# A change to a kernel

A Trainium2 kernel in Tile. Each change is traced through the code before it is run; then its result is given, and at the end why.

## The inputs

From the reference program:

~~~python
D_MODEL = 1024
BATCH = 1
SEQ = 2048
DEPTH = 1
DEC_BATCH = 1
DEC_SEQ = 64
PAST_LEN = 4096
CHUNK = 64
D_MIX = D_MODEL
D_DELTA = D_MIX // 2
D_POOL = D_MIX - D_DELTA
N_DHEADS = 4
HEAD_DIM = D_DELTA // N_DHEADS
D_QKV = 3 * D_DELTA
CONV_W = 4
POOL_WINDOWS = (2, 4, 8, 16)
N_POOL_GROUPS = len(POOL_WINDOWS)
POOL_GROUP = D_POOL // N_POOL_GROUPS
POOL_HIST = max(POOL_WINDOWS) - 1
D_IN = D_QKV + D_DELTA + 2 * N_DHEADS + D_POOL
D_FF = -(-8 * D_MODEL // (3 * 256)) * 256
EPS = 1e-6
kernel_name = "hybrid_gdn_pool_stream_step"
_drawn_inputs = setup_inputs
def setup_inputs(seed: int = 0) -> dict:
    key = jax.random.key(seed)
    ks = jax.random.split(key, 24)
    nrm = lambda k, shape, s: jax.random.normal(k, shape, jnp.float32) * s
    dt = jnp.exp(jax.random.uniform(ks[8], (DEPTH, N_DHEADS), jnp.float32, np.log(1e-3), np.log(0.1)))
    return {
        "x_prompt": nrm(ks[0], (BATCH, SEQ, D_MODEL), 1.0),
        "x_sample": nrm(ks[1], (DEC_BATCH, DEC_SEQ, D_MODEL), 1.0),
        "state_conv": nrm(ks[2], (DEPTH, DEC_BATCH, CONV_W - 1, D_QKV), 1.0),
        "state_delta": nrm(ks[3], (DEPTH, DEC_BATCH, N_DHEADS, HEAD_DIM, HEAD_DIM), 0.3),
        "state_pool": nrm(ks[4], (DEPTH, DEC_BATCH, POOL_HIST, D_POOL), 1.0),
        "norm1_w": 1.0 + nrm(ks[5], (DEPTH, D_MODEL), 0.05),
        "w_in": nrm(ks[6], (DEPTH, D_MODEL, D_IN), D_MODEL ** -0.5),
        "conv_w": nrm(ks[7], (DEPTH, CONV_W, D_QKV), CONV_W ** -0.5),
        "a_log": jnp.log(jax.random.uniform(ks[9], (DEPTH, N_DHEADS), jnp.float32, 1.0, 16.0)),
        "dt_bias": dt + jnp.log(-jnp.expm1(-dt)),
        "onorm_w": 1.0 + nrm(ks[10], (DEPTH, HEAD_DIM), 0.05),
        "pool_w": nrm(ks[11], (DEPTH, N_POOL_GROUPS, POOL_GROUP, POOL_GROUP), POOL_GROUP ** -0.5),
        "pool_scale": 1.0 + nrm(ks[12], (DEPTH, D_POOL), 0.1),
        "w_out": nrm(ks[13], (DEPTH, D_MIX, D_MODEL), D_MIX ** -0.5),
        "norm2_w": 1.0 + nrm(ks[14], (DEPTH, D_MODEL), 0.05),
        "w_gate": nrm(ks[15], (DEPTH, D_MODEL, D_FF), D_MODEL ** -0.5),
        "w_up": nrm(ks[16], (DEPTH, D_MODEL, D_FF), D_MODEL ** -0.5),
        "w_down": nrm(ks[17], (DEPTH, D_FF, D_MODEL), D_FF ** -0.5),
        "normf_w": 1.0 + nrm(ks[18], (D_MODEL,), 0.05),
    }
def setup_inputs(seed=0):
    import zlib
    import numpy as np
    out = dict(_drawn_inputs(seed))
    spreads = {}
    factors = {'onorm_w': 2.68}
    for name, (base, spread) in spreads.items():
        noise = np.random.default_rng([zlib.crc32(name.encode()), seed]).standard_normal(out[name].shape)
        drawn = base * np.exp(spread * noise) if base else spread * noise
        out[name] = __import__('jax').numpy.asarray(drawn.astype(out[name].dtype))
    for name, factor in factors.items():
        out[name] = (out[name] * factor).astype(out[name].dtype)
    return out
~~~

## The kernel

This version passes the check below. Parts that the changes do not touch are left out, as marked.

~~~python
import collections
import heapq
from contextlib import ExitStack
import concourse.bass as bass
import concourse.tile as tile
from concourse import mybir
from concourse._compat import with_exitstack
F16 = mybir.dt.float16
BF16 = mybir.dt.bfloat16
F32 = mybir.dt.float32
F32R = mybir.dt.float32r
AF = mybir.ActivationFunctionType
# ... lines 13 to 15 left out
P = 128
D = 1024
KT = D // P
SEQ = 2048
DEC = 64
NTOK = SEQ + DEC
C = 128
NF = 22
EPS = 1e-6
NH = 4
WIN = (2, 4, 8, 16)
HP = 15
PB = (512, 512, 512, 512)
NB = tuple(n + (DEC if j == 0 else 0) for j, n in enumerate(PB))
T0 = tuple(sum(NB[:j]) for j in range(len(NB)))
NBLK = len(PB)
MB = max(NB)
SO = PB[0] + 3
PSO = PB[0] + HP
# ... lines 35 to 38 left out
PX = PB[0] + 2 * HP + DEC
# ... lines 40 to 47 left out
class Machine:
# ... lines 49 to 51 left out
        self.nc, self.ops, self.seen, self.boost, self.n = nc, [], {}, 0, 0
# ... lines 53 to 56 left out
        self.wire = 0.0
# ... lines 58 to 61 left out
    def span(ap):
        size = mybir.dt.size(ap.dtype)
# ... lines 64 to 66 left out
        if ap.space == DRAM:
            W = t.shape[-1]
# ... lines 69 to 72 left out
        W = pat[0][0]
        row, lo = divmod(off, W)
# ... lines 75 to 81 left out
    def note(self, eng, name, args, kw):
# ... lines 83 to 87 left out
        first = "out" if "out" in kw else 0
# ... lines 89 to 110 left out
    def tile(self, name, tag, bufs, early, behind):
        self.tiles[name] = [tag, False, 0, 0.0, early]
        if behind:
            self.slots.setdefault(tag, [])
            self.later[tag] = bufs
        else:
            self.slots.setdefault(tag, [0.0] * bufs)
        self.queue.setdefault(tag, collections.deque()).append(name)
# ... lines 119 to 139 left out
        ps = any(x.space == PSUM for x in ins + [out])
# ... lines 141 to 248 left out
    def pick(self, ready, t):
        others = sorted(x for x in ready if x[2].kind != "r")
        if others:
            first = others[0]
            held = self.last == "r" and len(others) < len(ready) and t < min(x[2].ready + HOLD[x[0] >= 0] for x in others)
            if held:
                first = min(x for x in ready if x[2].kind == "r")
            ready.remove(first)
            heapq.heapify(ready)
            return first[2]
        return heapq.heappop(ready)[2]
    def run(self, op, t):
        op.start = t
        if op.eng == "tensor":
# ... lines 263 to 265 left out
            elif kind == "r":
                if op.ready <= free:
                    op.start = max(op.ready, free - (0.028 if self.last == "h" else 0.081))
                op.occ, op.lat = op.occ + 0.087, op.lat + 0.087
            elif self.last == "h":
                op.occ, op.lat = op.occ + 0.054, op.lat + 0.054
            else:
                op.occ, op.lat = op.occ + 0.02, op.lat + 0.02
            self.at, self.last = op.start, kind
# ... lines 275 to 281 stand in the diff
                other = "gpsimd" if op.eng == "vector" else "vector"
                more = min(max(self.busy[other] - t, 0.0), op.occ)
                op.occ, op.lat = op.occ + more, op.lat + more
                self.busy[op.eng] = t + op.occ
            self.free[op.eng] = t + op.occ
    def done(self, p, q):
        if p.eng == q.eng and p.eng != "sync":
            return p.start + (0.0 if p.eng == "tensor" else p.lat + self.OWN[p.eng] if id(p) in q.reads else p.occ)
# ... lines 290 to 292 left out
class Engine:
    def __init__(self, machine, eng):
        self.machine, self.eng = machine, eng
    def __getattr__(self, name):
        return lambda *args, **kw: self.machine.note(self.eng, name, args, kw)
class Pool:
    def __init__(self, machine, pool, early=False, behind=False):
        self.machine, self.pool, self.early, self.behind = machine, pool, early, behind
    def tile(self, shape, dtype, tag, name=None, bufs=1):
        t = self.pool.tile(shape, dtype, tag=tag, name=name, bufs=bufs)
        self.machine.tile(t.tensor.name, (id(self.pool), tag), bufs, self.early, self.behind)
        return t
@with_exitstack
def hybrid_kernel(ctx, tc, a, o):
    nc = machine = Machine(tc.nc)
    act = nc.scalar.activation
    tt = nc.vector.tensor_tensor
# ... lines 310 to 315 left out
    def mm(out, lhsT, rhs, start, stop, **kw):
        nc.tensor.matmul(out, lhsT, rhs, start=start, stop=stop, **kw)
        n = 1
        for d in out.shape[1:]:
            n *= d
        cost(n, rhs.dtype)
# ... lines 322 to 325 left out
        def __init__(self, gen, after=0.0, hot=False):
# ... lines 327 to 363 left out
    def pool(name, where=ctx, early=False, behind=False, **kw):
        return Pool(machine, where.enter_context(tc.tile_pool(name=name, bufs=1, **kw)), early, behind)
    cpool, wpool, opool = pool("cpool"), pool("wpool"), pool("opool")
# ... lines 367 to 371 left out
    cp1, gp = pool("cp1", p1, True), pool("gp", p1, True)
    x2d = dpool.tile([KT, P, NTOK], F32, tag="x2d", name="x2d")
    wpd = dpool.tile([KT, P, 512], F32, tag="wpd", name="wpd")
    od = dpool.tile([KT, P, PB[-2]], F32, tag="od", name="od")
    wsd = {"win": dpool.tile([21, 2, P, 1024], F32, tag="wnd", name="wnd"),
           "wout": dpool.tile([KT, 2, P, 1024], F32, tag="wod", name="wod")}
    gsd = {nm: dpool.tile([NF, P, 1024], F32, tag=f"g{nm}", name=f"g{nm}") for nm in KEEP}
    hpd = dpool.tile([NB2, 7, 4, P, N2], F32, tag="hpd", name="hpd")
    def psmm(name):
        if banks:
            banks.append(banks.pop(0))
        tag, n = banks[-1] if banks else ("mm", PSM)
        return psp.tile([P, 512], F32, tag=tag, name=name, bufs=n)
    psg = psmm
    def bank(i, name):
# ... lines 387 to 400 stand in the diff
    nc.vector.memset(onec, 1.0)
    qeps = cpool.tile([P, 1], F32, tag="qeps", name="qeps")
# ... lines 403 to 408 stand in the diff
        win = [("win", m) for m in range(21)]
        at = 5 + 4 * OUT_AFTER
        if j < NBLK - 1:
            plan += win[:at] + ([("wout", m) for m in range(KT)] if j else []) + win[at:]
        else:
            plan += win[:9] + win[17:] + win[9:17]
    plan += [("wout", m, i) for i in range(2) for m in range(KT)]
# ... lines 416 to 428 left out
    for op in order:
        if op[0] == "gu":
            plan.append(("gu", op[2]))
        else:
            plan += [("dn", m, *groups[op[2]]) for m in range(KT)] * len(halves(*op[1:])) if plain(*op[1:]) else [
                ("ds", m, *groups[op[2]]) for m in range(KT // 2)]
# ... lines 435 to 438 left out
    def wtiles(nm, second=False):
# ... lines 440 to 446 left out
    def prep():
        key = plan[state["at"]]
        state["at"] += 1
        if key in stored and key[0] != "gu":
            parts = []
            for i in range(2):
                t = wtiles(f"p{i}")[1]()
                nc.sync.dma_start(out=flat(t), in_=wsd[key[0]][key[1], i])
                parts.append(t)
        elif key[0] in ("win", "wout"):
            parts = []
            for i in range(2):
                raw, t = (f() for f in wtiles(f"p{i}"))
                src = a[key[0]][key[1]][:, 512 * i : 512 * i + 512]
                nc.sync.dma_start(out=raw, in_=wpd[key[1]] if key[0] == "wout" and i else src)
                if key == ("win", 0):
                    r3, h3, l3 = (x.rearrange("p (k c) -> p k c", c=P) for x in (raw, t[:, 0], t[:, 1]))
                    nc.gpsimd.memset(l3[:, :, 64:].bitcast(F32), 0.0)
                    nc.scalar.copy(l3[:, :, :64], r3[:, :, :64])
                    nc.scalar.copy(h3[:, :, :64], r3[:, :, :64])
                    tt(h3[:, :, 64:], r3[:, :, 64:], l3[:, :, :64].bitcast(F32), ALU.subtract)
                else:
                    wsplit(t, raw)
                parts.append(t)
            if len(key) == 2:
                due.append((key, [(wsd[key[0]][key[1], i], t) for i, t in enumerate(parts)]))
        elif key[0] == "dn":
            _, m, f0, G = key
            raw, parts = (f() for f in wtiles("d", m % 2 == 0))
            nc.sync.dma_start(out=raw[:, : G * P], in_=a["wd"][m][:, f0 * P : (f0 + G) * P])
            wsplit(parts, raw, G * P, nc.vector)
        elif key[0] == "ds":
            parts = prep_down(*key[1:])
        else:
            parts = prep_strassen(key)
        ready.append((key, parts))
        while due and due[0][0] != key:
            k, done = due.pop(0)
            for dst, t in done:
                nc.sync.dma_start(out=dst, in_=flat(t))
            stored.add(k)
# ... lines 488 to 503 left out
        for nm, src in (("11", "11"), ("S1", "21"), ("22", "22"), ("12", "12")):
            get(nm, src)
        for nm in ("S3", "S2", "S4"):
# ... lines 507 to 512 left out
        for i, nm in enumerate(FW):
# ... lines 514 to 517 left out
    def prep_down(m, f0, G):
# ... lines 519 to 530 left out
        for i, (nms, raw) in enumerate(((("11", "12"), top), (("S3", "S1"), s31), (("S2", "S4"), s24), (("22",), low[:, right]))):
            part = wtiles(f"d{nms[0]}", i % 2 == 1)[1]()
# ... lines 533 to 541 left out
    def weights(*key):
        weights_ahead()
        k, hl = ready.pop(0)
        assert k == key, (k, key)
        return hl
    def dense(ps, w, acts, lo, n, at=lambda k: (k // 4, k % 4), first=True, last=True):
# ... lines 548 to 555 left out
        ps = psg(nm)[:, :N2]
# ... lines 557 to 562 left out
    def split(dst, sl, src):
        nc.scalar.copy(dst[:, 0, sl], src)
        tt(dst[:, 1, sl], src, dst[:, 0, sl].bitcast(F32), ALU.subtract)
    class Block:
        def __init__(self, j):
# ... lines 568 to 570 left out
            self.kept = j == NBLK - 2
            self.nch = self.PB // C
            self.subs = S0 if self.dec else ((0, self.NB),)
            def segs(sample):
                if not self.dec:
                    return [(0, 0, self.PB, 0)]
                cut = S0[1][0]
                return [(0, 0, cut, 0), (1, 0, self.PB - cut, cut), (1, self.PB - cut, DEC, sample)]
            self.segs, self.psegs = segs(SO), segs(PSO)
            self.YW = SO + DEC if self.dec else self.PB
            self.PW = HP + (PSO + DEC if self.dec else self.PB)
    def stream_x(src, nm, t0, tag="xs"):
# ... lines 583 to 587 left out
    def rstd_pe(tag, r, src, subs, pool, ttag, tbufs):
        for lo, n in subs:
            rs = r[:, lo : lo + n]
            ps = psg(f"rp{tag}{lo}")
            for k in range(KT):
                sq = pool.tile([P, n], F32, tag=ttag, name=f"sq{k}{tag}{lo}", bufs=tbufs)
                act(sq[:, :n], src(k, lo, n), AF.Square)
                mm(ps[:, :n], ones, sq[:, :n], start=k == 0, stop=k == KT - 1)
# ... lines 596 to 601 stand in the diff
            for k in range(KT):
                x = src(k, lo, n)
                if k == 0:
                    act(rs, x, AF.Square)
                else:
                    sq = pool.tile([P, n], F32, tag=ttag, name=f"sq{k}{tag}{lo}", bufs=tbufs)
                    act(sq[:, :n], x, AF.Square)
                    eng.tensor_tensor(out=rs, in0=rs, in1=sq[:, :n], op=ALU.add)
# ... lines 610 to 616 stand in the diff
        nc.scalar.copy(four[:, :, 0, sl], src)
        tt(four[:, :, 1, sl], src, four[:, :, 0, sl].bitcast(F32), ALU.subtract)
    from_x0 = lambda k, lo, n: x0[k // 4][:, k % 4, lo : lo + n]
    def norm_stats(B):
        if B.j == 1:
            B.r = wpool.tile([P, 512], F32, tag="xc", name="rn1", bufs=XBUFS["xc"])
        else:
            B.r = cpool.tile([P, TB2], F32, tag="r", name=f"rn{B.j}")
        if B.j == 0:
            for _ in rstd_pe("n1_0", B.r, from_x0, S0, gp, "ext", 4):
                pass
        else:
            Chain(rstd(f"n1_{B.j}", B.r, stream_x(a["xT"], "xa", B.t0), [(0, B.NB)], gp, "ext", 4, nc.gpsimd))
    def norm_apply(B):
        hh = [bp.tile([P, 4, 2, MB], F32R, tag=f"h{i}", name=f"h{i}_{B.j}") for i in range(2)]
        B.h = [(k, hh[k // 4][:, k % 4]) for k in range(KT)]
        src = stream_x(a["xT"], "xb", B.t0)
        machine.boost = BOOST
        for lo, n in S0 if B.j == 0 else [(0, B.NB)]:
            sl = slice(lo, lo + n)
            for k in range(KT):
                w, h = n1w[:, k : k + 1], B.h[k][1]
                if B.j == 0:
                    t = from_x0(k, lo, n)
                    act(h[:, 0, sl], t, AF.Copy, scale=w)
                    stt(h[:, 1, sl], t, w, h[:, 0, sl].bitcast(F32), ALU.mult, ALU.subtract)
                else:
# ... lines 644 to 653 stand in the diff
            lo = B.subs[p][0] + b
            tt(dst, pp[p][:, b : b + n], B.r[:, lo : lo + n], ALU.mult)
        else:
            nc.scalar.copy(dst, pp[p][:, b : b + n])
    def project(B, *ms):
        ws = [weights("win", m) for m in ms]
        out = [[bank("ok"[i], f"pp{m}_{i}") if m == B.j == 0 else psmm(f"pp{B.j}_{m}_{lo}")
                for i, (lo, n) in enumerate(B.subs)] for m in ms]
        for ks in (range(4), range(4, KT)) if len(ms) > 1 else (range(KT),):
            for m, w, pss in zip(ms, ws, out):
# ... lines 664 to 667 left out
        return out if len(ms) > 1 else out[0]
    def one_k(B, m, w, ps, k, sl):
        t, c = B.h[k][1], slice(k % 4 * P, k % 4 * P + P)
        if m:
            for q, (wi, ai) in enumerate(((0, 0), (0, 1), (1, 0))):
                mm(ps, w[:, wi, c], t[:, ai, sl], start=k == 0 and q == 0, stop=k == KT - 1 and q == 2)
        else:
            cross = (ps, w[:, 1, c], t[:, 1, sl], False, False)
            both = (ps, w[:, 0, c], t[:, 0, sl], k == 0, k == KT - 1)
            for x in (both, cross) if k == 0 else (cross, both):
                mm(*x)
    B = Block(0)
# ... lines 680 to 685 left out
    for nm, w in CONSTS:
# ... lines 687 to 694 left out
    schist = names["sconv"].rearrange("p (m t) -> p m t", t=3)
    sphist = names["spool"].rearrange("p (m t) -> p m t", t=HP)
# ... lines 697 to 708 left out
    negm = cp1.tile([P, P], BF16, tag="negm", name="negm")
    nc.vector.tensor_copy(negm, lm_f[:, 7])
    negm2 = cp1.tile([P, P], BF16, tag="negm2", name="negm2")
    nc.vector.tensor_copy(negm2, lm_f[:, 7])
    nc.vector.memset(negm2[:DEC, DEC:], -1e30)
    id16 = cp1.tile([P, P], F16, tag="id16", name="id16")
    nc.vector.tensor_copy(id16, ident)
    idbf = cp1.tile([P, P], BF16, tag="idbf", name="idbf")
    nc.vector.tensor_copy(idbf, ident)
    chist = cp1.tile([P, 12, 3], F32, tag="chist", name="chist")
    nc.vector.memset(chist, 0.0)
    phist = cp1.tile([P, 4, HP], F32, tag="phist", name="phist")
    nc.vector.memset(phist, 0.0)
    Sp = cp1.tile([P, NH, P], F32, tag="Sp", name="Sp")
    nc.vector.memset(Sp, 0.0)
    def bc(t, nch, n):
        return t.unsqueeze(1).to_broadcast([t.shape[0], nch, n])
    fronts = []
    seqs = []
    class Front:
        def __init__(self, tag, B, h, Yqk, Yvz, c0):
            self.tag, self.B, self.h, self.Yqk, self.Yvz, self.c0 = tag, B, h, Yqk, Yvz, c0
            self.off = c0 * C
# ... lines 732 to 734 left out
        def ps(self, name):
            return bank(self.i % NLEV, name)
        def before(self, n, what):
            return lambda: self.i < n or getattr(fronts[self.i - n], what)
        def chunk(self, i, c):
            Y, r = (self.Yqk, i) if i < 2 else (self.Yvz, 0)
            return Y[:, r, self.off + c * C : self.off + (c + 1) * C]
        def e(self, t):
# ... lines 743 to 768 stand in the diff
            gt = lambda shape, dt, t, bufs, n="": gp.tile(shape, dt, tag=t, name=f"{t.split('_')[0]}{n}_{tag}", bufs=bufs)
            slot = self.i % NLEV
            lev = lambda dt, t, n="", shape=[P, 2, C], bufs=1: gt(shape, dt, f"{t}_{slot}", bufs, n)
            yield self.before(NOUT, "used")
            kn = self.kn = gt([P, 3, 2], F32, "kn", NOUT + 1)
            ktl = self.ktl = gt([P, 2, P], F32, "ktl", NOUT)
# ... lines 775 to 781 left out
            act(kn[:, 2], kn[:, 2], AF.Ln, bias=epsc)
            act(kn[:, 0], kn[:, 2], AF.Exp, scale=0.5)
            act(kn[:, 1], kn[:, 2], AF.Exp, scale=-1.0)
            tt(kn[:, 1], kn[:, 1], self.e(1), ALU.mult)
            ts(kn[:, 2], kn[:, 1], -1.0, None, ALU.mult)
# ... lines 787 to 793 stand in the diff
            n = DEC if self.h is None else C
# ... lines 795 to 806 stand in the diff
            ps = self.ps(f"gr_{tag}")
            for c in range(2):
                ck = slice(self.off + c * C, self.off + (c + 1) * C)
                mm(ps[:, c * 2 * C : (c + 1) * 2 * C], chunk(1, c), self.Yqk[:, :, ck], start=True, stop=True)
            v = ps.rearrange("p (c t n) -> p c t n", t=2, n=C)
            for c in range(2):
                stt(U[:, c], v[:, c, 1, :], kn[:, 1, c : c + 1], U[:, c], ALU.mult, ALU.mult)
            tt(Gam, v[:, :, 0, :], Gam, ALU.mult)
# ... lines 815 to 817 left out
            for l in range(nlev):
                Um = lev(F16, "Um", l, bufs=2)
                nc.gpsimd.tensor_tensor(out=Um, in0=U, in1=bc(lmask[:, l], 2, C), op=ALU.mult)
                new = TV32 if l == nlev - 1 else lev(F16, f"TV{l % 2}", l, [P, 2, 2, C])
                py = self.ps(f"py{l}_{tag}")
                for c in range(2):
                    mm(py[:, c * C : (c + 1) * C], Um[:, c], id16 if l == 0 else TV[:, 0, c], start=True, stop=True)
                if l == 0:
                    idb = bc(id16, 2, C)
                    tt(new[:, 0], idb, two(py), ALU.subtract)
                    nc.gpsimd.tensor_tensor(out=new[:, 1], in0=idb, in1=Um, op=ALU.subtract)
                else:
                    Yt = lev(F16, "Yt", l)
                    nc.scalar.copy(Yt, two(py))
                    yield LAT_A
                    pt = self.ps(f"pt{l}_{tag}")
                    for c in range(2):
                        mm(pt[:, c * C : (c + 1) * C], TV[:, 1, c], Yt[:, c], start=True, stop=True)
                    for c in range(2):
                        mm(pt[:, (c + 2) * C : (c + 3) * C], Yt[:, c], TV[:, 1, c], start=True, stop=True)
                    tt(new, TV, pt.rearrange("p (t c n) -> p t c n", t=2, n=C), ALU.subtract)
# ... lines 839 to 844 left out
            for c in range(2):
                mm(pf[:, c * C : (c + 1) * C], U[:, c], T[:, c], start=True, stop=True)
            tt(F, F, two(pf), ALU.subtract)
            yield LAT_F
            px = self.ps(f"px0_{tag}")
            for c in range(2):
                mm(px[:, c * C : (c + 1) * C], F[:, c], V[:, c], start=True, stop=True)
            tt(T, V, two(px), ALU.add)
            yield LAT_D
            yield self.before(NX, "used")
            X = self.X = gt([P, 2, C], F32, "X", NX)
            px = self.ps(f"px1_{tag}")
            for c in range(2):
                mm(px[:, c * C : (c + 1) * C], F[:, c], T[:, c], start=True, stop=True)
            tt(X, V, two(px), ALU.add)
            self.levels = True
            ptr2 = self.ps(f"ptv_{tag}")
            vtk = self.vtk = gt([P, 2, P], F32, "vtk", NX)
# ... lines 863 to 868 left out
    class Head:
        def __init__(self, tag, B, h, Yqk, Yvz):
            self.tag, self.B, self.h, self.Yqk, self.Yvz = tag, B, h, Yqk, Yvz
            self.prior, self.done = seqs[-1] if seqs else None, False
            seqs.append(self)
            self.f = [Front(f"{tag}{i}", B, h, Yqk, Yvz, 2 * i) for i in range(1 if h is None else 2)]
            for i, f in enumerate(self.f):
                Chain(f.all(), LAT_SILU + 0.5 * i, True)
            Chain(self.all(), LAT_SILU, True)
        def norm(self, W, po, qsq):
            osq = gp.tile([P, 512], F32, tag="osq", name=f"osq_{self.tag}", bufs=2)
            act(osq[:, :W], po[:, :W], AF.Square)
# ... lines 881 to 887 stand in the diff
            nc.gpsimd.tensor_tensor(out=osq[:, :W], in0=osq[:, :W], in1=self.Yvz[:, 1, :W], op=ALU.mult)
            return osq
        def squares(self, W):
            qsq = gp.tile([P, 512], F32, tag="osq", name=f"qsq_{self.tag}", bufs=2)
            act(qsq[:, :W], self.Yqk[:, 0, :W], AF.Square, scale=P * EPS**0.5)
            return qsq
        def all(self):
            yield lambda: (self.prior is None or self.prior.done) and self.f[0].done
            yield from self.sample() if self.h is None else self.prompt()
            self.done = True
        def prompt(self):
# ... lines 899 to 902 left out
            for f in self.f:
                yield lambda: f.done
                for c in range(2):
                    pk = bank("k", f"pk{c}_{f.tag}")
                    mm(pk[:, :P], f.chunk(1, c), S, start=True, stop=True)
                    rhs = gp.tile([P, P], F32, tag="rhs", name=f"rhs{c}_{f.tag}", bufs=2)
                    stt(rhs, pk[:, :P], f.e(0)[:, c : c + 1], f.vtk[:, c, :], ALU.mult, ALU.subtract)
                    yield LAT_D
                    mm(pk[:, P : 2 * P], f.X[:, c], rhs, start=True, stop=True)
                    vn = gp.tile([P, P], F32, tag="vn", name=f"vn{c}_{f.tag}", bufs=2)
                    act(vn, pk[:, P : 2 * P], AF.Copy, scale=f.kn[:, 2, c : c + 1])
                    yield LAT_D
                    osl = slice((f.c0 + c) * C, (f.c0 + c + 1) * C)
                    mm(pk[:, 2 * P : 3 * P], f.ktl[:, c, :], vn, start=True, stop=True)
                    mm(po[:, osl], S, f.Qd[:, c, :], start=True, stop=False)
                    mm(po[:, osl], vn, f.QKG[:, c], start=False, stop=True)
# ... lines 919 to 921 left out
            osq = yield from self.norm(512, po, qsq)
# ... lines 923 to 927 left out
        def sample(self):
# ... lines 929 to 932 left out
            vnm = gp.tile([P, PX], F32, tag="ext", name=f"vnm_{tag}", bufs=4)[:, :512].rearrange(
                "p (c i n) -> p c i n", i=2, n=P)
# ... lines 935 to 958 left out
            osq = yield from self.norm(2 * C, po, qsq)
            split4(self.B.o4, slice(PB[0], MB), osq[:, : 2 * C].rearrange("p (h n) -> p h n", n=DEC))
    def rows(B, pab):
# ... lines 962 to 984 left out
        for lo, n in chunks:
            nc.vector.tensor_tensor_scan(Rt[0:4, lo : lo + n], ones[0:4, :n], Rt[0:4, lo : lo + n], 0.0,
                                         ALU.mult, ALU.add)
        for c, (lo, n) in enumerate(chunks):
# ... lines 989 to 994 left out
        for c, (lo, n) in enumerate(chunks):
            mm(pc[:n, c * 12 : c * 12 + 12], Rt[:, lo : lo + n], sel12, start=True, stop=True)
        act(EC[:, :nch, :], pc[:, : 12 * nch].rearrange("p (c t) -> p c t", t=12), AF.Exp)
        if B.dec:
            ECs = B.ECs = cp1.tile([P, 3, 2], F32, tag="ECs", name="ECs")
            for i in range(2):
                t = slice(i * DEC, (i + 1) * DEC)
                act(ECs[t], pc[t, 12 * nch : 12 * nch + 12].rearrange("p (t c i) -> p t c i", t=3, i=2)[:, :, :, i], AF.Exp)
            YW += DEC
        nc.vector.tensor_copy(Ghl[0:32, :YW], Rt[0:32, :YW])
        tt(Ghl[32:64, :YW], Rt[0:32, :YW], Ghl[0:32, :YW].bitcast(F32), ALU.subtract)
    stash = [wpool.tile([P, 512], F32, tag="xc", name=f"st{i}", bufs=XBUFS["xc"]).rearrange("p (i n) -> p i n", i=2) for i in range(2)]
    def silu(Yt, nm):
        E = gp.tile([P, SO + P], F32, tag="w2", name=f"E{nm}", bufs=2)[:, : Yt.shape[1]]
        act(E, Yt, AF.Exp, scale=-1.0)
        act(E, E, AF.Ln, bias=onec)
        act(E, E, AF.Exp, scale=-1.0)
        tt(Yt, Yt, E, ALU.mult)
    def head_project(B, h, first=None):
        j = B.j
        if len(heads) >= NY:
            drain(lambda: heads[-NY].done)
        Yqk = gp.tile([P, 2, 512], F32, tag="Yqk", name=f"Yqk{j}_{h}", bufs=NY)
        Yvz = gp.tile([P, 2, 512], F32, tag="Yvz", name=f"Yvz{j}_{h}", bufs=NY)
        Yi = [Yqk[:, 0], Yqk[:, 1], Yvz[:, 0], Yvz[:, 1]]
        hs = slice(h * DEC, (h + 1) * DEC)
        Si = [stash[i // 2][:, i % 2, hs] for i in range(4)]
        for i in range(3):
            m = 4 * i + h
            ext = gp.tile([P, PX], F32, tag="ext", name=f"ext{j}_{m}", bufs=4)
            nc.gpsimd.tensor_copy(ext[:, 0:3], chist[:, m, :])
            if B.dec:
                nc.gpsimd.tensor_copy(ext[:, SO : SO + 3], schist[:, m, :])
            pp = first if first and i == 0 else project(B, 1 + 4 * h + i)
            for p, b, n, dst in B.segs:
# ... lines 1030 to 1036 stand in the diff
                    stt(y, ext[:, lo + t : lo + t + n], convw[:, m, t : t + 1], y, ALU.mult, ALU.add)
        pp = project(B, 4 + 4 * h)
        for p, b, n, dst in B.segs:
            evict(B, Yi[3][:, dst : dst + n] if dst < B.PB else Si[3], pp, p, b, n)
        for i, Yt in enumerate(Yi):
            silu(Yt, f"{i}_{j}_{h}")
        out = [Head(f"p{j}_{h}_", B, h, Yqk, Yvz)]
        if B.dec and h == NH - 1:
# ... lines 1045 to 1048 left out
    def pool_group(B, g, pp):
        j, PW, win = B.j, B.PW, WIN[g]
        pe = gp.tile([P, PX], F32, tag="ext", name=f"pe{j}_{g}", bufs=4)
        nc.gpsimd.tensor_copy(pe[:, 0:HP], phist[:, g, :])
        if B.dec:
            nc.gpsimd.tensor_copy(pe[:, PSO : PSO + HP], sphist[:, g, :])
        for p, b, n, dst in B.psegs:
# ... lines 1056 to 1062 stand in the diff
            lo = 2 * step - 1
            nc.gpsimd.tensor_tensor(out=nx[:, lo:PW], in0=cur[:, lo:PW], in1=cur[:, lo - step : PW - step],
                                    op=ALU.add)
            cur, step = nx, 2 * step
        dd = gp.tile([P, PX], F32, tag="pw", name=f"pd{j}_{g}", bufs=2)
        stt(dd[:, HP:PW], cur[:, HP:PW], 1.0 / win, pe[:, HP:PW], ALU.mult, ALU.subtract)
        if j == 0:
            tt(dd[:, HP : HP + 16], cur[:, HP : HP + 16], pcnt[:, g, :], ALU.mult)
            tt(dd[:, HP : HP + 16], dd[:, HP : HP + 16], pe[:, HP : HP + 16], ALU.subtract)
        yield 8.0
        if B.kept:
            nc.sync.dma_start(out=od[4 + g], in_=dd[:, HP:PW])
            return
        yield lambda: B.o is not None
        for s0, sn, dst in [(0, B.PB, 0)] + ([(B.PB, DEC, PSO)] if B.dec else []):
            split(B.o[4 + g], slice(s0, s0 + sn), dd[:, HP + dst : HP + dst + sn])
    def fold_pool():
        for g in range(4):
            ts(poolw[:, g, :], poolw[:, g, :], psc[:, g : g + 1], None, ALU.mult)
            for i in range(2):
# ... lines 1083 to 1088 left out
                mm(ps, poolw[:, g, :], t, start=True, stop=True)
                nc.scalar.copy(t, ps)
                nc.sync.dma_start(out=wpd[sl, :, g * P : (g + 1) * P].rearrange("m p c -> p m c"), in_=t3)
                yield LAT_APPLY
    def new_o(B, pool=None, tag="op", bufs=2):
        four = [(pool or opool).tile([P, 4, 2, MB], F32R, tag=tag or f"h{k}", name=f"op{k}_{B.j}", bufs=bufs) for k in range(2)]
        B.o, B.o4 = [four[k // 4][:, k % 4] for k in range(KT)], four[0]
    def pools(B):
        for gs in ((0,), (1,), (2,), (3,)) if B.dec else ((0,), (1,), (2, 3)):
            pps = project(B, *(17 + g for g in gs))
            for g, pp in zip(gs, pps if len(gs) > 1 else (pps,)):
# ... lines 1100 to 1113 stand in the diff
                    tt(x, ps[:, :n], x, ALU.add)
                    nc.sync.dma_start(out=x2d[m, :, B.t0 + lo : B.t0 + lo + n], in_=x)
    def stats2(b, pool, tag, tbufs):
        r = cpool.tile([P, TB2], F32, tag="r", name=f"r{b}")
        src = stream_x(x2d, f"xd{b}_", TB2 * b)
        yield from rstd(f"n2_{b}", r, src, SUBS2, pool, tag, tbufs, nc.gpsimd)
# ... lines 1120 to 1129 left out
        for k in range(4):
# ... lines 1131 to 1133 left out
            gt(out=t3, in0=b22, in1=b12, op=ALU.subtract)
# ... lines 1135 to 1138 left out
            gt(out=b12, in0=b12, in1=b11, op=ALU.subtract)
# ... lines 1140 to 1143 left out
            gt(out=t2, in0=b22, in1=b12, op=ALU.subtract)
# ... lines 1145 to 1155 left out
    for j in range(NBLK):
        first = None
        if j:
            pab, first = project(B, 0, 1)
        else:
            pab = project(B, 0)
        machine.boost = HOT_ROWS
        rows(B, pab)
        machine.boost = 0
        blocks.append(B)
        nxt = Block(j + 1) if j + 1 < NBLK else None
        B.heads, B.pools = [], []
# ... lines 1168 to 1187 left out
        if nxt is not None:
            pools(B)
            norm_apply(nxt)
        prev, B = B, (nxt if nxt is not None else B)
    hq = {}
    def load_h(b, names):
        for nm in names:
            for k in range(4):
# ... lines 1196 to 1201 left out
                nc.scalar.copy(t[:, 0], raw)
                (nc.gpsimd if b and k in HPOOL else nc.vector).tensor_tensor(
                    out=t[:, 1], in0=raw, in1=t[:, 0].bitcast(F32), op=ALU.subtract)
# ... lines 1205 to 1208 left out
    machine.boost = BOOST
# ... lines 1210 to 1213 left out
    machine.boost = 0
    out_proj(last_prev)
    stats0.wait()
    hA = [bp.tile([P, 6, 2, N2], F32R, tag=f"h{i}", name=f"hA{i}") for i in range(2)]
    for i in range(12):
        hq.setdefault(FH[i // 4], []).append(hA[i // 6][:, i % 6])
    Chain(load_h(0, FH[:3]))
# ... lines 1221 to 1227 stand in the diff
    p1.close()
    f2 = pool("f2", behind=True)
    wq["pool"] = f2
    banks += [("mm", PSM), ("bk", 1), ("mm", PSM), ("bo", 1), ("mm", PSM)] + [(f"b{i}", 1) for i in range(NLEV)]
    for nm in FH[3:]:
# ... lines 1233 to 1236 left out
    def new_y(b):
        ys = [f2.tile([P, 2, N2], F32, tag=f"y{m}", name=f"y{m}_{b}") for m in range(KT)]
# ... lines 1239 to 1241 left out
    def final_norm(b, ys):
        for i in range(2):
            rf = cpool.tile([P, TB2], F32, tag="r", name=f"rf{b}_{i}")
            src = lambda k, *_: ys[k][:, i]
            yield from rstd(f"nf{b}_{i}_", rf, src, [(0, N2)], f2, "t", TB, nc.gpsimd)
            for k in range(KT):
# ... lines 1248 to 1251 left out
        lo = b * TB2 + i * N2
        stt(y, y, nfw[:, k : k + 1], rf[:, :N2], ALU.mult, ALU.mult)
        nc.sync.dma_start(out=o["yT"][k, :, lo : lo + N2], in_=y)
    def last_norm(b, ys, i, done):
        rf = tmp(f"rf{b}_{i}")
        for k in range(KT):
# ... lines 1258 to 1265 left out
        ps = psg(f"rpnf{b}_{i}")[:, :N2]
        mm(ps, ones, rf, start=True, stop=False)
        mm(ps, ones, sq, start=False, stop=True)
        act(rf, ps, AF.Ln, bias=epsc, scale=1.0 / D)
        act(rf, rf, AF.Exp, scale=-0.5)
# ... lines 1271 to 1277 left out
        machine.boost = HURRY
        what(*args)
        machine.boost = 0
    def by_half(n):
        return [(k, wi, 0) for k in range(n) for wi in (0, 1)] + [(k, 0, 1) for k in range(n)]
    def gate_up(b, f):
# ... lines 1284 to 1286 left out
        def add(ps, nw, nh, first=False):
            for n, (i, wi, ai) in enumerate(by_half(4)):
                mm(ps, w[nw][:, wi, i * P : (i + 1) * P], hq[nh][i][:, ai, :], start=first and n == 0, stop=n == 11,
                   skip_group_check=not first)
# ... lines 1291 to 1337 left out
    def factors(b, f, u, v):
# ... lines 1339 to 1341 left out
        def split(nm, x):
            hi, lo = t[nm]
# ... lines 1344 to 1347 left out
        for nm, x in (("11", u[:, 0]), ("21", v[:, 0]), ("22", v[:, 1])):
# ... lines 1349 to 1353 left out
        for nm, x in (("T1", u[:, 1]), ("T2", t2), ("T3", t3), ("T4", t4)):
            split(nm, x)
        return t
    def down_strassen(b, gi, hs, ys):
        f0, G = groups[gi]
        for m in range(KT // 2):
            w = weights("ds", m, f0, G)
            x, y, z = (psmm(f"d{i}{b}_{gi}_{m}")[:, :N2] for i in "xyz")
            for ps, nw, nh, j, i in ((x, "11", "11", 0, 0), (y, "S1", "T1", 1, 1), (z, "12", "21", 0, 0), (x, "S2", "T2", 0, 1),
                                     (y, "S4", "22", 0, 1), (x, "S3", "T3", 1, 1), (x, "22", "T4", 1, 0)):
                first = nw in ("11", "S1", "12")
# ... lines 1365 to 1381 left out
    for op in order:
        b = op[1]
        if op[0] == "gu":
# ... lines 1385 to 1390 left out
            if b in SDOWN:
                gi = max(g for g, (f0, G) in enumerate(groups) if f0 <= f)
                if plain(b, gi):
                    if f == groups[gi][0] or f == groups[gi][0] + 2:
                        two = opool.tile([P, 2, 2, TB2], F32R, tag="op", name=f"h3l{f}", bufs=2)
                    for i in range(2):
                        split(two[:, f % 2], slice(i * N2, (i + 1) * N2), h3[f][:, i])
                    h3[f] = two[:, f % 2]
# ... lines 1399 to 1413 left out
                    Chain(last_norm(b, ys[b], *which, done))
                down(b, op[2], hs, ys[b], which, done)
            if op[2] == len(groups) - 1 and b + 1 < NB2:
                nxt = Chain(between(b))
# ... lines 1418 to 1429 stand in the diff
LAT_F = 1.2
LAT_TV = 2.0
LAT_G = 4.53
LAT_SILU = 7.08
LAT_STAT = 1.63
LAT_APPLY = 1.69
# ... lines 1436 to 1442 stand in the diff
WAIT_STAT = 8.46
CONSTS = (("ident", 128), ("convw", 48), ("onw", 1), ("psc", 4), ("pcnt", 64), ("poolw", 512), ("sgn", 1),
          ("dtb", 1), ("alog", 1), ("sel12", 12), ("sel", 4), ("sconv", 36), ("spool", 60), ("sdelta", 512))
def _layout(inp):
# ... lines 1447 to 1452 left out
    r["xT"] = xa.T.reshape(KT, P, NTOK)
# ... lines 1454 to 1464 left out
    for h in range(NH):
# ... lines 1466 to 1541 left out
~~~

## The check

Each version is built for the chip and then run in the instruction-level simulator with its race detector on. The run must end, and the outputs must be finite and agree with the reference within bounds. A version can fail by a data race, a semaphore race, a deadlock, NaN or inf, wrong values, a read of memory that it has not written, or a refusal by the build. The simulator fills memory that was never written with NaN and refuses most reads of bytes that still belong to an earlier tile. Tile gives a tile its slot at its first write; tiles of one tag take their slots in the order in which the code first writes them, while other ready work may be reordered; a deadlock over slots is found when the kernel is built. The race detector takes semaphore waits and drains, with what follows from them, as order. Queue order serves between TensorE's matmuls and transposes, except in the row-tile case below; on another engine it does not order a compute instruction's write after an earlier compute instruction's read, whatever the distance. It also counts as data races, when nothing orders them, two engines on one PSUM bank and 32-partition quadrant, reads included; two matmuls from different row tiles of one tiling mode into one bank and quadrant; and two Pool instructions in which different Q7 cores both read or both write the same 16 partitions, the cores being counted from each operand's start partition. A wait on an engine's compute instruction covers its earlier compute instructions. Most reads of SBUF or PSUM bytes last written under another tensor's name are refused, padding included.

## Change 1, to the kernel above

~~~diff
--- before.py
+++ after.py
@@ -275,7 +275,7 @@
             self.free["tensor"] = op.start + op.occ
         elif op.eng == "sync":
             self.free["sync"] = t + op.occ
-            self.wire = max(self.wire, t + op.occ) + op.size / (400e3 if op.size > 300000 else 320e3)
+            self.wire = max(self.wire, t + op.occ) + op.size / (320e3 if op.size < 300000 else 400e3)
             op.lat = self.wire + 1.35 - t
         else:
             if op.port:
@@ -387,14 +387,15 @@
         return psp.tile([P, 512], F32, tag=f"b{i}", name=name, bufs=1)
     x0 = [opool.tile([P, 4, NB[0]], F32, tag="op", name=f"x0_{i}", bufs=2) for i in range(2)]
     S0 = (0, NB[0] // 2), (NB[0] // 2, NB[0] // 2)
-    for lo, n in S0:
-        for i in range(2):
-            nc.sync.dma_start(out=x0[i][:, :, lo : lo + n],
-                              in_=a["xT"][4 * i : 4 * i + 4, :, lo : lo + n].rearrange("k p t -> p k t"))
     CW = a["consts"].shape[1]
     consts = cp1.tile([P, CW], F32, tag="consts", name="consts")
     ones = cpool.tile([P, P], F32, tag="ones", name="ones")
     nc.vector.memset(ones, 1.0)
+    idle = psmm("idle")
+    for i in range(WARM):
+        mm(idle[:, :P], ones, ones, start=True, stop=True)
+    onesr = cpool.tile([P, P], F32R, tag="onesr", name="onesr")
+    nc.vector.tensor_copy(onesr, ones)
     epsc = cpool.tile([P, 1], F32, tag="epsc", name="epsc")
     nc.vector.memset(epsc, EPS)
     onec = cpool.tile([P, 1], F32, tag="onec", name="onec")
@@ -403,6 +404,10 @@
     nc.vector.memset(qeps, P * EPS * EPS)
     nw = cpool.tile([P, 3 * KT], F32, tag="nw", name="nw")
     nc.sync.dma_start(out=nw, in_=a["nw"])
+    for lo, n in S0:
+        for i in range(0, KT, 2):
+            nc.sync.dma_start(out=x0[i // 4][:, i % 4 : i % 4 + 2, lo : lo + n],
+                              in_=a["xT"][i : i + 2, :, lo : lo + n].rearrange("k p t -> p k t"))
     n1w, n2w, nfw = (nw[:, i * KT : (i + 1) * KT] for i in range(3))
     plan = []
     for j in range(NBLK):
@@ -596,6 +601,11 @@
             act(rs, ps[:, :n], AF.Ln, bias=epsc, scale=1.0 / D)
             act(rs, rs, AF.Exp, scale=-0.5)
             yield (lo, n)
+    def colsum(ps, x, hi, lo):
+        nc.scalar.copy(hi, x)
+        tt(lo, x, hi.bitcast(F32), ALU.subtract)
+        mm(ps, onesr, hi, start=True, stop=False)
+        mm(ps, onesr, lo, start=False, stop=True)
     def rstd(tag, r, src, subs, pool, ttag, tbufs, eng):
         for lo, n in subs:
             rs = r[:, lo : lo + n]
@@ -610,7 +620,7 @@
                 yield LAT_STAT
             yield WAIT_STAT
             ps = psg(f"rp{tag}{lo}")
-            mm(ps[:, :n], ones, rs, start=True, stop=True)
+            colsum(ps[:, :n], rs, *(pool.tile([P, n], F32R, tag=ttag, name=f"{i}{tag}{lo}", bufs=tbufs) for i in ("hi", "lo")))
             act(rs, ps[:, :n], AF.Ln, bias=epsc, scale=1.0 / D)
             act(rs, rs, AF.Exp, scale=-0.5)
     def split4(four, sl, src):
@@ -644,10 +654,10 @@
                     t = src(k, lo, n)
                     stt(t, t, w, B.r[:, sl], ALU.mult, ALU.mult)
                     split(h, sl, t)
-            if B.j == lo == 0:
-                machine.boost = 2 * BOOST
-                prep()
-                machine.boost = BOOST
+                if B.j == lo == 0 and k == 1:
+                    machine.boost = 2 * BOOST
+                    prep()
+                    machine.boost = BOOST
         machine.boost = 0
     def evict(B, dst, pp, p, b, n):
         if B.j == 0:
@@ -743,26 +753,26 @@
             if self.h is None:
                 return self.B.ECs[:, t]
             return self.B.EC[:, self.c0 : self.c0 + 2, 4 * t + self.h]
-        def rowmm(self, ps, start):
+        def rowmm(self, ps):
             G = self.B.Ghl
             if self.h is None:
                 for h in range(NH):
                     mm(ps[:, h * DEC : (h + 1) * DEC], selp[:, h, :].to_broadcast([P, P]), G[:, SO : SO + DEC],
-                       start=start, stop=start or h == NH - 1)
+                       start=True, stop=True)
             else:
                 mm(ps[:, : 2 * C], selp[:, self.h, :].to_broadcast([P, P]), G[:, self.off : self.off + 2 * C],
-                   start=start, stop=True)
+                   start=True, stop=True)
         def negmm(self, ps):
             G = self.B.Ghl
             if self.h is None:
                 for h in range(NH):
                     mm(ps[:, h * DEC : (h + 1) * DEC], G[:, SO : SO + P], seln[:, h, :].to_broadcast([P, DEC]),
-                       start=False, stop=False)
+                       start=False, stop=h == NH - 1, skip_group_check=True)
             else:
                 for c in range(2):
                     at = self.off + c * C
                     mm(ps[:, c * C : (c + 1) * C], G[:, at : at + C], seln[:, self.h, :].to_broadcast([P, C]),
-                       start=False, stop=False)
+                       start=False, stop=c == 1, skip_group_check=True)
         def all(self):
             tag, chunk = self.tag, self.chunk
             two = lambda ps: ps[:, : 2 * C].rearrange("p (c n) -> p c n", n=C)
@@ -787,7 +797,7 @@
             yield self.before(NLEV, "levels")
             TV32 = lev(F32, "TV32", "", [P, 2, 2, C])
             gb = self.ps(f"gb_{tag}")
-            self.rowmm(gb, True)
+            self.rowmm(gb)
             EG = TV32[:, 0]
             act(EG, two(gb), AF.Exp)
             EL = self.EL = gt([P, NH if self.h is None else 2, 1], F32, "EL", NOUT)
@@ -795,12 +805,11 @@
             nc.gpsimd.tensor_copy(EL, EG.rearrange("p c n -> p (c n)").rearrange("p (e n) -> p e n", n=n)[:, :, n - 1 : n])
             Qd = self.Qd = gt([P, 2, C], F32, "Qd", NOUT)
             tt(Qd, self.Yqk[:, 0, self.off : self.off + 2 * C].rearrange("p (c n) -> p c n", n=C), EG, ALU.mult)
-            dd = self.ps(f"dd_{tag}")
-            mm(dd[:, : 2 * C], idbf, bc(negm2 if self.h is None else negm, 2, C), start=True, stop=False)
-            self.negmm(dd)
-            self.rowmm(dd, False)
+            mm(gb[:, : 2 * C], idbf, bc(negm2 if self.h is None else negm, 2, C), start=False, stop=False,
+               skip_group_check=True)
+            self.negmm(gb)
             Gam = self.QKG = gt([P, 2, C], F32, "Gam", NOUT)
-            act(Gam, two(dd), AF.Exp)
+            act(Gam, two(gb), AF.Exp)
             U = lev(F32, "Gst")
             nc.gpsimd.tensor_tensor(out=U, in0=Gam, in1=bc(ident, 2, C), op=ALU.subtract)
             yield LAT_G
@@ -881,7 +890,10 @@
             tt(osq[:, :W], osq[:, :W], qsq[:, :W], ALU.add)
             yield LAT_A
             ps = bank("k", f"os_{self.tag}")
-            mm(ps[:, :W], ones, osq[:, :W], start=True, stop=True)
+            if seqs[-1] is self and self.B.j == NBLK - 1:
+                mm(ps[:, :W], ones, osq[:, :W], start=True, stop=True)
+            else:
+                colsum(ps[:, :W], osq[:, :W], *(gp.tile([P, 512], F32R, tag="osh", name=f"os{i}_{self.tag}", bufs=2)[:, :W] for i in "hl"))
             act(osq[:, :W], ps[:, :W], AF.Ln, bias=qeps, scale=1.0 / P)
             act(osq[:, :W], osq[:, :W], AF.Exp, scale=-0.5)
             stt(osq[:, :W], po[:, :W], onw, osq[:, :W], ALU.mult, ALU.mult)
@@ -1030,7 +1042,7 @@
                 evict(B, ext[:, 3 + dst : 3 + dst + n], pp, p, b, n)
             nc.gpsimd.tensor_copy(chist[:, m, :], ext[:, B.PB : B.PB + 3])
             if B.dec:
-                nc.sync.dma_start(out=o["csamp"][m], in_=ext[:, SO + DEC : SO + DEC + 3])
+                nc.gpsimd.tensor_copy(schist[:, m, :], ext[:, SO + DEC : SO + DEC + 3])
             for y, lo, n in [(Yi[i], 0, B.PB)] + ([(Si[i], SO, DEC)] if B.dec else []):
                 act(y, ext[:, lo : lo + n], AF.Copy, scale=convw[:, m, 0:1])
                 for t in range(1, 4):
@@ -1056,7 +1068,7 @@
             evict(B, pe[:, HP + dst : HP + dst + n], pp, p, b, n)
         nc.gpsimd.tensor_copy(phist[:, g, :], pe[:, B.PB : B.PB + HP])
         if B.dec:
-            nc.sync.dma_start(out=o["psamp"][g], in_=pe[:, PSO + DEC : PSO + DEC + HP])
+            nc.gpsimd.tensor_copy(sphist[:, g, :], pe[:, PSO + DEC : PSO + DEC + HP])
         cur, step = pe, 1
         while step < win:
             nx = gp.tile([P, PX], F32, tag="pw", name=f"pw{j}_{g}_{step}", bufs=2)
@@ -1100,14 +1112,15 @@
                 B.pools.append(Chain(pool_group(B, g, pp)))
     def out_proj(B):
         acts = [(k, B.o[k]) for k in (4, 5, 6, 7, 0, 1, 2, 3)]
+        first = 4 if B.kept else KT - 1
         late = [B.j - NBLK + 2] if B.j >= NBLK - 2 else []
         src = stream_x(a["xT"], "xc", B.t0, "xc")
-        for ms in ((0, 1), *((m,) for m in range(2, KT))) if B.kept else ((m,) for m in range(KT)):
+        for ms in ((0, 1), *((m,) for m in range(2, KT))) if B.kept or B.j == NBLK - 1 else ((m,) for m in range(KT)):
             ws = [weights("wout", m, *late) for m in ms]
             for lo, n in B.subs:
                 xs = [src(m, lo, n) for m in ms]
                 pss = [psmm(f"pz{B.j}_{m}_{lo}") for m in ms]
-                for part in (acts[:4], acts[4:]) if len(ms) > 1 else (acts,):
+                for part in (acts[:first], acts[first:]) if len(ms) > 1 else (acts,):
                     for w, ps in zip(ws, pss):
                         dense(ps, w, part, lo, n, first=part[0] is acts[0], last=part[-1] is acts[-1])
                 for m, x, ps in zip(ms, xs, pss):
@@ -1221,7 +1234,7 @@
     drain(lambda: all(g.done for g in B.heads) and all(c.done for c in B.pools))
     out_proj(B)
     drain()
-    for nm, t in (("cprompt", chist), ("pprompt", phist)):
+    for nm, t in (("cprompt", chist), ("pprompt", phist), ("csamp", schist), ("psamp", sphist)):
         nc.sync.dma_start(out=o[nm].rearrange("m p t -> p m t"), in_=t)
     for nm, t in (("dprompt", Sp), ("dsamp", Ss)):
         nc.sync.dma_start(out=o[nm].rearrange("h k v -> k h v"), in_=t)
@@ -1418,12 +1431,13 @@
     drain()
     machine.issue()
 AHEAD = 3
+WARM = 12
 PSM = 3
 BOOST = 100000
 HOLD = 0.4, 3.0
 BACKLOG, IDLE, AHEAD_OPS = 4.0, 0.0, 400
 MARGIN = {"tensor": 0.25, "vector": 0.1, "scalar": 0.1, "gpsimd": 0.1, "sync": 2.0}
-NY, NLEV, NOUT, NX = 3, 3, 5, 3
+NY, NLEV, NOUT, NX = 3, 3, 4, 2
 XBUFS = {"xs": 4, "xc": 3}
 LAT_A = 1.5
 LAT_D = 1.5
@@ -1436,7 +1450,7 @@
 TB = 7
 LATER = 1
 HURRY = 400
-KEEP = ("S1", "S2", "S3", "S4")
+KEEP = ("11", "S1", "S2", "12", "S3", "S4", "22")
 HOT_ROWS = BOOST
 HPOOL = (0, 1, 2, 3)
 LAT_LOAD = 0.6
~~~

### Trace

1. The hunks in order.
- `self.wire`: comparison rewritten, cost model only.
- `x0` loads moved behind the `nw` load, 8 DMAs of two k-tiles. New PSUM tile `idle` (tag `mm`), 12 matmuls. New `onesr`, F32R, in `cpool`.
- `colsum` added. `rstd` calls it with two F32R tiles of tag `ttag`.
- `prep()` moved inside the k loop, at `k == 1`.
- `rowmm` always uses `start=True, stop=True`. `negmm` gains `stop` and `skip_group_check`.
- Tile `dd` removed; the mask matmul and `negmm` now go into `gb` with `start=False`.
- `Head.norm` uses `colsum` with new tag `osh`, 2 bufs.
- `csamp` and `psamp` are first copied into `schist` and `sphist`, then stored at the end.
- `out_proj`: new split point `first`, pairing (0, 1) also for the last block.
- Constants: `WARM = 12`, `NOUT` 4, `NX` 2, `KEEP` with 7 names.

2. `wire`: the two forms differ only at a size of exactly 300000 and steer the order of issue alone.

3. `x0` loads: i = 0, 2, 4, 6 write `x0[0][:, 0:2]`, `x0[0][:, 2:4]`, `x0[1][:, 0:2]`, `x0[1][:, 2:4]`, for lo = 0 and 288 with n = 288. That covers 8 k-tiles and 576 columns. `x0[0]` is still written before `x0[1]`.

4. `idle`: each matmul reads `ones` after its `memset`, with `start=True`. The tile has no reader and its `mm` slot frees after the twelfth. `onesr` is written by `tensor_copy` ahead of every `colsum`.

5. `colsum` in `rstd`: `hi` is written by `nc.scalar.copy`, `lo` by `tt`, and both are live until the two matmuls. That needs two slots of the tag: `ext` has 4, `t` has `TB = 7`; the `stats2` callers are left out. The first matmul has `start=True`, the second adds on the same columns. Both operands are F32R in SBUF, and `act(rs, ps...)` writes `rs` after its two readers. `osh` has 2 bufs for its two tiles and adds 2 × 2048 bytes per partition, while `onesr` adds 512; smaller `NOUT` and `NX` give space back. The total cannot be formed.

6. `prep()`: the condition `B.j == lo == 0 and k == 1` holds exactly once, so `plan` advances by the same count.

7. Prompt front, `h` not None. `rowmm` is one matmul over `ps[:, : 2 * C]`, columns 0 to 255, 128 partitions, `start=True`. It clears the bank's bits and sets them on all 256 columns. `act(EG, two(gb), AF.Exp)` reads it; ScalarE reads leave bits alone. The mask matmul over `gb[:, : 2 * C]` with `start=False` adds, and `negmm` adds on 0..127 and 128..255. The sum is row + mask + neg, the same three terms as in the old `dd`. The mask matmul writes `gb` after the ScalarE read of the same tile, a dependency Tile tracks. This path is sound.

8. Sample front, `h is None`, block 0. Do all 256 columns still carry their written-bit after `rowmm`? The Trainium skill, "PSUM — Partial Sum Buffer", states that a first matmul clears the bits of the whole 2 KiB bank on the quadrants it writes, keeps the data, and that a later matmul without the flag overwrites where the bit is clear. `gb` is `[P, 512]` F32, one bank. The loop `mm(ps[:, h * DEC : (h + 1) * DEC], ..., start=True, stop=True)` runs:
- h = 0: clear bank, set 0..63.
- h = 1: clear bank, set 64..127.
- h = 2: clear bank, set 128..191.
- h = 3: clear bank, set 192..255.
All four write 128 partitions, so all quadrants are hit. Only columns 192..255 keep bits. The data of all four survive, so `EG`, `EL` and `Qd` are right as before.

9. Next comes `mm(gb[:, : 2 * C], idbf, bc(negm2 ...), start=False, ...)`. On columns 0..191 the bit is clear: the mask overwrites the row term. On 192..255 it adds. `negmm` then adds on each 64-column slice, the bits being set by the mask matmul. In the old code `dd` opened with one `start=True` matmul over all 256 columns, and the four row matmuls had `start=False`. Now `Gam` for heads 0, 1 and 2 is exp(mask + neg) with no row term; head 3 is right. `skip_group_check=True` stands on these matmuls, so the group check does not stop them.

10. Is the damage finite or infinite? `selp` picks the cumulative row G_j per column, and `seln` supplies the term per partition, -G_i by its name. The scan in `rows` accumulates the log decay, which is negative, so the correct unmasked exponent G_j - G_i is at most 0. Without G_j it is -G_i, positive and growing along the 64 tokens. The lines that form the per-token decay are left out. From the inputs, A = exp(`a_log`) lies in 1..16 and dt is log-uniform in 0.001..0.1; with a unit-variance projection inside the softplus the mean step is about 1.6 · A · dt. For A = 8, dt = 0.03 that is 0.4 per token, 25 over 64 tokens, and exp(25) is 7e10. fp32 overflows only past 88, which needs A · dt near 0.85.

11. The narrower type decides. `U = Gam - ident`, scaled by `v[:, c, 1, :]` and `kn[:, 1]`, then `Um = lev(F16, "Um", ...)` receives `U * lmask`. F16 ends at 65504, about exp(11.1). The scaling is a key correlation near 0.1 times a gate near 0.5, if `self.e(1)` carries the gate alone, so overflow needs an exponent near 14, or A · dt above about 0.14. Per head, with A uniform and dt log-uniform, that holds in roughly a third of draws; across three heads in about seven of ten. Smaller exponents still feed entries far above 1 into the F16 tiles `TV` and `Yt`, which multiply level upon level over 64 tokens and so reach 65504 from exponents of only a few units. An inf in `Um`, `TV` or `Yt` meets zeros of `id16` or of the triangular factor in the next matmul and gives NaN, which flows to `X`, `dsamp` and the sample columns of `yT`.

12. `schist[:, m, :]` is read into `ext[:, SO : SO + 3]` before the new GpSimd copy overwrites it, once per m, only in block 0. Both span partitions 0..127, so each Q7 core keeps its own 16. Source columns 579..581 lie below `PX` = 606. `sphist` likewise: 591..605, with `PSO + DEC` = 591. The final DMAs read after those copies and before `p1.close()`. The line that builds `names` is left out.

13. `out_proj`: for the kept block `first = 4`, unchanged. For block 3 the parts are 7 and 1 activations; `first=part[0] is acts[0]` and `last=part[-1] is acts[-1]` each hold once. Two PSUM tiles are live against `PSM = 3`, and weights are asked in order 0, 1, 2, matching `plan`.

14. `NOUT = 4`, `NX = 2`: the waits `self.before(NOUT, "used")` and `self.before(NX, "used")` use the same constants as the `bufs`, so front i waits for front i-2 to be used, which precedes it in head order. The lines that use `gsd`, the tiles named by `KEEP`, are left out.

15. Weighing. The lost row term in step 9 is certain on every schedule, since all these matmuls are on TensorE in program order. No race, unwritten read or build refusal shows in the printed lines; space and slot deadlock stay open but unshown. The sample output is wrong in any case, and the growth in step 11 makes an F16 overflow more likely than finite error. The forecast is a failure by inf or NaN, with finite wrong values second.

Verdict before the run: it produces NaN or inf (chance of passing: 3 in 100).

### Result

The version produced NaN or inf.

~~~text
NonfiniteError: the PE array's copy of I-7581's weights has 5 nonfinite elements, 0.030517578125%
~~~

## Trying a fix

Step 8 found this fault, and steps 9 to 11 its growth. The share 0.030517578125% is 5 of 16384, one 128×128 stationary operand, likely `Um[:, c]` of the sample front. `rowmm` must leave bits set on all 256 columns; only its head loop needs mending.

~~~diff
--- before.py
+++ after.py
@@ -759,5 +759,5 @@
                 for h in range(NH):
                     mm(ps[:, h * DEC : (h + 1) * DEC], selp[:, h, :].to_broadcast([P, P]), G[:, SO : SO + DEC],
-                       start=True, stop=True)
+                       start=h == 0, stop=True, skip_group_check=h > 0)
             else:
                 mm(ps[:, : 2 * C], selp[:, self.h, :].to_broadcast([P, P]), G[:, self.off : self.off + 2 * C],
~~~

Head 0 clears the bank and sets columns 0..63. Heads 1 to 3 find clear bits, overwrite their own columns and set them, so `EG` keeps its values and mask and `negmm` add to all four row terms. Space and slots are unchanged. `skip_group_check` follows the form of the later accumulating matmuls, since head 0's `stop=True` leaves no group open. The main risk is a second fault after the stopping point, such as a race or error bound. Chance of passing: 86 in 100.

The patched version passed the check.

The pass confirms that the head loop of `rowmm` was the fault, and it ran the rest of change 1 along with it; the patched version was not run on a chip. The patch cures the fault and gives up nothing: `gb` still carries mask, negative and row terms on both fronts. A separate tile for the sample front, as `dd` was, would also serve if one `start=True` matmul over all 256 columns opened it and the row matmuls into it had `start=False`. That `Um[:, c]` is the operand stays likely only, resting on left-out lines for the size of the exponent.

## Why change 1 failed

The deciding rule is in the Trainium skill, "PSUM — Partial Sum Buffer": a first matmul clears the written-bits of the whole bank on its quadrants, and a later matmul without the flag overwrites where the bit is clear. Before the change the same four `start=True` matmuls did no harm, because `gb` was only read; the sums were formed in `dd`, opened by one matmul over all 256 columns. The skill reports the rule as measured on trn2, with no error raised, so a chip would compute wrong sample values too (not run).

The trace in hindsight. Steps 8 and 9 decided it and hold. Steps 10 and 11 rested on left-out lines and guesses: the sign of `seln` "by its name", the decay per token, and the factors 0.1 and 0.5. The message fits an overflow but does not name the tile; the run stopped there, so the flow to `X`, `dsamp` and `yT` was not seen. The failing run settled space and slot deadlock. The patched version accumulates into `gb` on both fronts and passes, so sharing the tile was sound, as step 7 found for the prompt fronts, and the run showed no second fault.

To carry over. When `start=False` matmuls are to add onto earlier results in a PSUM tile that no transpose writes, list on each branch every earlier matmul into that bank and quadrant in order: each `start=True` one clears all the bits there, and every one sets the bits of its own columns. Only the columns whose bit is set at the end are added to. Several `start=True` writes to column slices of one bank and quadrant leave only the last slice accumulating.
